# A change to a kernel

A Trainium2 kernel in Tile. Each change is traced through the code before it is run; then its result is given, and at the end why.

## The inputs

From the reference program:

~~~python
D_MODEL = 1024
BATCH = 1
SEQ = 1024
DEPTH = 2
N_MEM = 256
D_MAIN = D_MODEL
N_POOL_GROUPS = 4
POOL_WINDOWS = (2, 4, 8, 16)
POOL_GROUP = D_MAIN // N_POOL_GROUPS
FOX_HEADS = 16
FOX_HEAD_DIM = D_MAIN // FOX_HEADS
MEM_HEADS = 4
MEM_HEAD_DIM = 128
D_MEM = MEM_HEADS * MEM_HEAD_DIM
D_MIX = D_MAIN + D_MEM
D_IN = 2 * D_MIX
N_A = DEPTH // 2
N_B = DEPTH - N_A
Q_BLOCK = 128
ALPHA = (2 * DEPTH) ** 0.25
BETA = (8 * DEPTH) ** -0.25
LN_EPS = 1e-5
kernel_name = "yoco_pool_fox_memory_deepnorm"
_drawn_inputs = setup_inputs
def setup_inputs(seed: int = 0) -> dict:
    key = jax.random.key(seed)
    ks = jax.random.split(key, 12)
    x = jax.random.normal(ks[0], (BATCH, SEQ, D_MODEL), jnp.float32)
    mem = jax.random.normal(ks[1], (BATCH, N_MEM, D_MODEL), jnp.float32)
    w_in = jax.random.normal(ks[2], (DEPTH, D_MODEL, D_IN), jnp.float32) * D_MODEL ** -0.5
    w_mem_kv = jax.random.normal(ks[3], (DEPTH, D_MODEL, 2 * D_MEM), jnp.float32) * D_MODEL ** -0.5
    w_out = jax.random.normal(ks[4], (DEPTH, D_MIX, D_MODEL), jnp.float32) * (D_MIX ** -0.5 * BETA)
    ln_g = 1.0 + 0.02 * jax.random.normal(ks[5], (DEPTH, D_MODEL), jnp.float32)
    ln_b = 0.02 * jax.random.normal(ks[6], (DEPTH, D_MODEL), jnp.float32)
    pool_w = jax.random.normal(ks[7], (N_A, N_POOL_GROUPS, POOL_GROUP, POOL_GROUP), jnp.float32) * POOL_GROUP ** -0.5
    pool_scale = 1.0 + 0.1 * jax.random.normal(ks[8], (N_A, D_MAIN), jnp.float32)
    w_kv_shared = jax.random.normal(ks[9], (D_MODEL, 2 * D_MAIN + FOX_HEADS), jnp.float32) * D_MODEL ** -0.5
    b_forget = jax.random.uniform(ks[10], (FOX_HEADS,), jnp.float32, 1.0, 5.0)
    return {"x": x, "mem": mem, "w_in": w_in, "w_mem_kv": w_mem_kv, "w_out": w_out,
            "ln_g": ln_g, "ln_b": ln_b, "pool_w": pool_w, "pool_scale": pool_scale,
            "w_kv_shared": w_kv_shared, "b_forget": b_forget}
def setup_inputs(seed=0):
    import zlib
    import numpy as np
    out = dict(_drawn_inputs(seed))
    spreads = {}
    factors = {'mem': 3.305,
     'w_mem_kv': 3.125,
     'pool_scale': 4.015,
     'b_forget': 22.04,
     'w_kv_shared': 3.273}
    for name, (base, spread) in spreads.items():
        noise = np.random.default_rng([zlib.crc32(name.encode()), seed]).standard_normal(out[name].shape)
        drawn = base * np.exp(spread * noise) if base else spread * noise
        out[name] = __import__('jax').numpy.asarray(drawn.astype(out[name].dtype))
    for name, factor in factors.items():
        out[name] = (out[name] * factor).astype(out[name].dtype)
    return out
~~~

## The kernel

This version passes the check below.

~~~python
from contextlib import ExitStack
from itertools import islice
import concourse.bass as bass
import concourse.tile as tile
from concourse import mybir
from concourse._compat import with_exitstack
from concourse.masks import make_identity
F32 = mybir.dt.float32
F32R = mybir.dt.float32r
BF16 = mybir.dt.bfloat16
F16 = mybir.dt.float16
I32 = mybir.dt.int32
AF = mybir.ActivationFunctionType
ALU = mybir.AluOpType
AX = mybir.AxisListType
P = 128
S = 1024
D = 1024
KT = D // P
ST = S // P
NH = 512
HEADS = 16
MH = 4
NMEM = 256
WINDOWS = (2, 4, 8, 16)
ALPHA = 4.0 ** 0.25
LN_EPS = 1e-5
MSCALE = 128.0 ** -0.5
NEG = -1.0e30
FW = 256 + HEADS
PE = mybir.EngineType.PE
FRAC = (0.4, 0.6)
LAG = 4
APART = 6 * NH
PSCALE = 2.0 ** 15
SHARE = (1,1,1,1,1,1,1,1)
class Fill:
    def __init__(self):
        self.units, self.left, self.due = [], 0, 0
    def add(self, units, cols):
        self.units.append(units)
        self.left += cols
    def pump(self, cols):
        self.due += cols
        while self.due > 0 and self.units:
            n = next(self.units[0], None)
            if n is None:
                self.units.pop(0)
            else:
                self.due -= n
                self.left -= n
        if not self.units:
            self.due = self.left = 0
def run(units):
    for _ in units:
        pass
@with_exitstack
def trunk_kernel(ctx, tc, x, xT, memT, win, wk, wv0, wv, wmk, wmv, wout, poolw, pscale, lng, lnb, bforget, out):
    nc = tc.nc
    const = ctx.enter_context(tc.tile_pool(name="const", bufs=1))
    pool = ctx.enter_context(tc.tile_pool(name="pool", bufs=2))
    small = ctx.enter_context(tc.tile_pool(name="small", bufs=4))
    psum = ctx.enter_context(tc.tile_pool(name="psum", bufs=2, space=bass.MemoryType.PSUM))
    for _ in range(4):
        nc.vector.memset(small.tile([P, 8], F32, tag="edge", name="edge"), 0.0)
    dram = ctx.enter_context(tc.tile_pool(name="dram", bufs=1, space=bass.MemoryType.DRAM))
    count, low = [0], [False]
    since = [0]
    warm = pool.tile([P, NH], BF16, tag="w", name="warm", bufs=6)
    nc.vector.memset(warm, 0.0)
    idle = psum.tile([P, NH], F32, tag="O", name="idle", bufs=1)
    for _ in range(9):
        nc.tensor.matmul(idle, warm[:, :P], warm, start=True, stop=True)
    def nm(tag):
        count[0] += 1
        return f"{tag}{count[0]}"
    def sb(shape, tag, bufs, dt=F32, where=None):
        return (where or pool).tile(shape, dt, tag=tag, name=nm(tag), bufs=bufs)
    def ps(shape, tag, bufs):
        return psum.tile(shape, F32, tag=tag, name=nm(tag), bufs=bufs)
    def G(shape=(P, S), dt=F32):
        return sb(list(shape), "G", 4, dt)
    def T(shape=(P, S), dt=F32R):
        return sb(list(shape), "T", 6, dt)
    def MK(shape, dt=F32R):
        return sb(list(shape), "MK", 4, dt)
    def raw(shape):
        return sb(list(shape), "raw", 3)
    def wt(shape):
        return sb(list(shape), "w", 6, F32R)
    def tiny(n, dt=F32):
        return small.tile([P, n], dt, tag=f"s{n}{dt}", name=nm("s"))
    def w_slots(tags, where):
        def tiles(k):
            tag, bufs = tags[k]
            if tag == "w":
                return [[wt([P, NH]) for _ in range(2)] for _ in range(2)]
            if tag == "MK":
                pair = [MK([P, 2, NH]) for _ in range(2)]
            elif tag == "PG":
                pair = [sb([P, 2, NH], "P", 4, F32R), sb([P, 2, NH], "G", 4, F32R)]
            else:
                pair = [sb([P, 2, NH], tag, bufs, F32R, where) for _ in range(2)]
            return [[t[:, j, :] for j in range(2)] for t in pair]
        return tiles
    def hi_lo(hi, lo, src):
        nc.scalar.copy(hi, src)
        nc.vector.tensor_tensor(lo, src, hi.bitcast(F32), ALU.subtract)
    def split_w(src_dram, shape):
        r = raw(shape)
        nc.sync.dma_start(r, src_dram)
        h, l = wt(shape), wt(shape)
        if low[0]:
            nc.gpsimd.tensor_scalar(h, r, 1.0, 1.0, ALU.mult, ALU.mult)
        else:
            nc.scalar.copy(h, r)
        (nc.gpsimd if low[0] else nc.vector).tensor_tensor(l, r, h.bitcast(F32), ALU.subtract)
        return h, l
    ident = const.tile([P, P], F32, name="ident")
    make_identity(nc, ident)
    invc = const.tile([P, 16], F32, name="invc")
    for t in range(16):
        nc.vector.memset(invc[:, t : t + 1], 1.0 / (t + 1))
    psc = const.tile([P, 8], F32, name="psc")
    pschalf = const.tile([P, 8], F32, name="pschalf")
    edge = const.tile([P, 40], F32, name="edge")
    nc.vector.memset(edge, 0.0)
    def mm3(acc, terms):
        for i, (a, b) in enumerate(terms):
            nc.tensor.matmul(acc, a, b, start=i == 0, stop=i == len(terms) - 1)
    def slab(pieces_dram, XH, XL, evac, banks=("pj", 3)):
        accs = [ps([P, NH], *banks) for _ in range(2)]
        for pc in range(2):
            ready = isinstance(pieces_dram, list)
            h, l = pieces_dram[pc] if ready else split_w(pieces_dram[pc], [P, 4, P])
            for n in range(2):
                for k in range(4):
                    kt = pc * 4 + k
                    for i, (a, b) in enumerate(((h, XH), (h, XL), (l, XH))):
                        nc.tensor.matmul(
                            accs[n], a[:, k, :], b[:, kt, n * NH : (n + 1) * NH],
                            start=kt == 0 and i == 0, stop=kt == KT - 1 and i == 2,
                        )
                        if kt == KT - 1 and i == 2:
                            evac(slice(n * NH, (n + 1) * NH), accs[n])
                        since[0] += NH
                        yield NH
    SLAB = 48 * NH
    def gate(acc, dst):
        nc.scalar.activation(dst, acc, AF.Tanh, scale=0.5)
        nc.vector.scalar_tensor_tensor(dst, dst, 1.0, acc, ALU.add, ALU.mult)
    def mem_kv(l):
        mh = [T([P, 4, NMEM]) for _ in range(2)]
        ml = [T([P, 4, NMEM]) for _ in range(2)]
        for q in range(4):
            r = raw([P, 2, NMEM])
            nc.sync.dma_start(r, memT[:, 2 * q : 2 * q + 2, :])
            hi_lo(mh[q // 2][:, 2 * (q % 2) : 2 * (q % 2) + 2, :], ml[q // 2][:, 2 * (q % 2) : 2 * (q % 2) + 2, :], r)
        kh, kl = MK([P, MH, NMEM]), MK([P, MH, NMEM])
        vh, vl = MK([P, 2, NH]), MK([P, 2, NH])
        for h in range(MH):
            acc = ps([P, NH], "pj", 3)
            for pc in range(2):
                a, b = split_w(wmk[l, h, pc], [P, 4, P])
                for k in range(4):
                    for i, (w, m) in enumerate(((a, mh), (a, ml), (b, mh))):
                        nc.tensor.matmul(
                            acc[:, :NMEM], w[:, k, :], m[pc][:, k, :],
                            start=pc == 0 and k == 0 and i == 0, stop=pc == 1 and k == 3 and i == 2,
                        )
            hi_lo(kh[:, h, :], kl[:, h, :], acc[:, :NMEM])
        accs = [ps([P, NH], "pj", 3) for _ in range(2)]
        for kt in range(KT):
            a, b = split_w(wmv[l, kt], [P, NH])
            for i, (m, w) in enumerate(((mh, a), (ml, a), (mh, b))):
                for mt in range(2):
                    nc.tensor.matmul(
                        accs[mt], m[kt // 4][:, kt % 4, mt * P : (mt + 1) * P], w,
                        start=kt == 0 and i == 0, stop=kt == KT - 1 and i == 2,
                    )
        for mt in range(2):
            hi_lo(vh[:, mt, :], vl[:, mt, :], accs[mt])
        return kh, kl, vh, vl
    def transposes(src, n, dst_h, dst_l, view=lambda t: t):
        for g in range((n + 3) // 4):
            m = min(4, n - 4 * g)
            t = ps([P, 4, P], "T", 2)
            for j in range(m):
                nc.tensor.transpose(t[:, j, :], src[:, (4 * g + j) * P : (4 * g + j + 1) * P], ident)
            hi_lo(dst_h(g, m), dst_l(g, m), view(t[:, :m, :]))
        since[0] = 0
    def gate_units(w_dram, dst, XH, XL):
        return slab(w_dram, XH, XL, lambda cols, acc: gate(acc, dst[:, cols]))
    def mem_attention(l, XH, XL, kv, qtile, ytile, yd):
        kh, kl, vh, vl = kv
        qs = []
        for h in range(MH):
            qh, ql = qtile(), qtile()
            run(slab(win[l, 8 + h], XH, XL, lambda cols, acc: hi_lo(qh[:, cols], ql[:, cols], acc)))
            qs.append((qh, ql))
        ys, gs = [ytile() for _ in range(MH)], [G() for _ in range(MH)]
        pt, fill = {}, Fill()
        for h in range(MH):
            fill.add(gate_units(win[l, 20 + h], gs[h], XH, XL), SLAB)
        def probs(i):
            p = sb([P, MH, NMEM], "P", 4)
            m, ms, sm, r = tiny(MH), tiny(MH), tiny(MH), tiny(MH)
            for hp in range(2):
                lg = ps([P, 2, NMEM], "L", 2)
                for j in range(2):
                    h = 2 * hp + j
                    qh, ql = (t[:, i * P : (i + 1) * P] for t in qs[h])
                    mm3(lg[:, j, :], ((qh, kh[:, h, :]), (qh, kl[:, h, :]), (ql, kh[:, h, :])))
                two = slice(2 * hp, 2 * hp + 2)
                nc.vector.tensor_reduce(m[:, two], lg, AX.X, ALU.max, negate=True)
                nc.vector.tensor_scalar(ms[:, two], m[:, two], MSCALE, None, ALU.mult)
                for j in range(2):
                    h = 2 * hp + j
                    nc.scalar.activation(
                        p[:, h, :], lg[:, j, :], AF.Exp, bias=ms[:, h : h + 1], scale=MSCALE, accum_out=sm[:, h : h + 1],
                    )
            nc.vector.reciprocal(r, sm)
            for h in range(MH):
                nc.vector.tensor_scalar(p[:, h, :], p[:, h, :], r[:, h : h + 1], 0.5, ALU.mult, ALU.mult)
            return p
        def turn(i, p):
            if i % 2 == 0:
                pt[i // 2] = [[T([P, 4, 2 * P]) for _ in range(2)] for _ in range(2)]
            th, tl = pt[i // 2]
            o = slice((i % 2) * P, (i % 2) * P + P)
            transposes(
                p.rearrange("p h m -> p (h m)"), 2 * MH, lambda g, m: th[g][:, :m, o], lambda g, m: tl[g][:, :m, o],
            )
        def values(c, h):
            acc = ps([P, 2 * P], "O", 1)
            terms = []
            for mt in range(2):
                a, b = vh[:, mt, h * P : (h + 1) * P], vl[:, mt, h * P : (h + 1) * P]
                th, tl = (t[h // 2][:, 2 * (h % 2) + mt, :] for t in pt[c])
                terms += [(a, th), (a, tl), (b, th)]
            mm3(acc, terms)
            nc.vector.tensor_copy(ys[h][:, c * 2 * P : (c + 1) * 2 * P], acc)
        last = None
        with tc.manual_schedule(engines={PE}):
            for t in range(ST + 2):
                part = fill.left / (5 * max(1, ST - t))
                if t < ST:
                    p = probs(t)
                fill.pump(part)
                for h in range(MH):
                    if t >= 3 and t % 2 == 1:
                        values((t - 3) // 2, h)
                    fill.pump(part if h < 3 else 0)
                if last is not None:
                    turn(t - 1, last)
                fill.pump(part)
                last = p if t < ST else None
                if t == ST - 1:
                    fill.pump(float("inf"))
        for h in range(MH):
            nc.vector.tensor_tensor(ys[h], ys[h], gs[h], ALU.mult)
            nc.sync.dma_start(yd[:, h, :], ys[h])
    def out_proj(l, wtile, yd, resid, XH, XL, dst):
        gb = []
        for v in (lng, lnb):
            t = sb([P, D], "P", 4)
            nc.sync.dma_start(t, v[l].partition_broadcast(P))
            gb.append(t)
        ws = [{}, {}]
        for kk in (4, 5, 0, 1, 2, 3):
            for nh in range(2):
                h, lo = wtile(len(ws[0]) + len(ws[1]))
                for j in range(2):
                    r = raw([P, NH])
                    nc.sync.dma_start(r, wout[l, nh, 2 * kk + j])
                    hi_lo(h[j], lo[j], r)
                ws[nh][kk] = (h, lo)
        for sp in range(ST // 2):
            accs = [[ps([P, NH], *bank) for _ in range(2)] for bank in (("pj", 3), ("L", 2))]
            for c in (2, 0, 1):
                src, yh, yl = T([P, 4, 2 * P], F32), T([P, 4, 2 * P]), T([P, 4, 2 * P])
                nc.sync.dma_start(src, yd[c, :, :, sp * 2 * P : (sp + 1) * 2 * P])
                hi_lo(yh, yl, src)
                for a in range(2):
                    for nh in range(2):
                        for k in range(4):
                            kt = 4 * c + k
                            wh, wl = (w[kt % 2] for w in ws[nh][kt // 2])
                            for i, (y, w) in enumerate(((yh, wh), (yh, wl), (yl, wh))):
                                nc.tensor.matmul(
                                    accs[a][nh], y[:, k, a * P : (a + 1) * P], w,
                                    start=kt == 8 and i == 0, stop=kt == 7 and i == 2,
                                )
            for a in range(2):
                s = 2 * sp + a
                rows = slice(s * P, (s + 1) * P)
                z = G()
                nc.sync.dma_start(z, resid[rows, :])
                stats = tiny(12)
                for nh in range(2):
                    zn = z[:, nh * NH : (nh + 1) * NH]
                    nc.vector.scalar_tensor_tensor(zn, zn, ALPHA, accs[a][nh], ALU.mult, ALU.add)
                    nc.vector.bn_stats(stats[:, 6 * nh : 6 * nh + 6], zn)
                mv, v, sd, r, t = tiny(2), tiny(1), tiny(1), tiny(1), tiny(1)
                nc.vector.bn_aggr(mv, stats.rearrange("p (a b) -> p a b", a=2))
                nc.vector.tensor_scalar(v, mv[:, 1:2], LN_EPS, None, ALU.add)
                nc.scalar.activation(sd, v, AF.Sqrt)
                nc.vector.reciprocal(r, sd)
                nc.vector.tensor_scalar(t, r, r, v, ALU.mult, ALU.mult)
                nc.vector.tensor_scalar(t, t, -0.5, 1.5, ALU.mult, ALU.add)
                nc.vector.tensor_tensor(r, r, t, ALU.mult)
                for cols in (slice(0, NH), slice(NH, D)) if s == ST - 1 else (slice(0, D),):
                    nc.vector.scalar_tensor_tensor(z[:, cols], z[:, cols], mv[:, 0:1], gb[0][:, cols], ALU.subtract, ALU.mult)
                for cols in (slice(0, NH), slice(NH, D)) if s == ST - 1 else (slice(0, D),):
                    nc.vector.scalar_tensor_tensor(z[:, cols], z[:, cols], r, gb[1][:, cols], ALU.mult, ALU.add)
                    nc.sync.dma_start(dst[rows, cols], z[:, cols])
                if XH is not None:
                    transposes(
                        z, KT,
                        lambda g, m: XH[:, 4 * g : 4 * g + m, rows], lambda g, m: XL[:, 4 * g : 4 * g + m, rows],
                    )
    XH, XL = (sb([P, KT, S], "A", 2, F32R) for _ in range(2))
    def load_x(kt, parts=1):
        r = T(dt=F32)
        for i in range(parts):
            cols = slice(i * S // parts, (i + 1) * S // parts)
            nc.sync.dma_start(r[:, cols], xT[kt, :, cols])
            hi_lo(XH[:, kt, cols], XL[:, kt, cols], r[:, cols])
    first = [[split_w(win[0, 0, 0], [P, 4, P])], []]
    load_x(0, 2)
    first[1].append(split_w(win[0, 1, 0], [P, 4, P]))
    for kt in range(1, 4):
        load_x(kt)
    for f in range(2):
        first[f].append(split_w(win[0, f, 1], [P, 4, P]))
    for kt in range(4, KT):
        load_x(kt)
    nc.sync.dma_start(psc, pscale)
    nc.vector.tensor_scalar(pschalf, psc, 0.5, None, ALU.mult)
    x1 = dram.tile([S, D], F32, name="x1")
    y0d = dram.tile([3, P, 4, S], F32, name="y0d")
    y1d = dram.tile([3, P, 4, S], F32, name="y1d")
    with tc.tile_pool(name="in0", bufs=1) as in0:
        def bt():
            return sb([P, S], "B", 8, F32R, in0)
        def pool_group(g):
            w = WINDOWS[g]
            pms = []
            for f in (2 * g, 2 * g + 1):
                u = sb([P, S], "P", 4)
                run(slab(
                    first[f] if g == 0 else win[0, f], XH, XL, lambda cols, acc: nc.scalar.copy(u[:, cols], acc),
                    ("L", 2) if f == 1 else ("pj", 3),
                ))
                cur, sh = u, 1
                while sh < w:
                    nxt = G()
                    nc.vector.tensor_tensor(nxt[:, sh:], cur[:, sh:], cur[:, : S - sh], ALU.add)
                    nc.vector.tensor_copy(nxt[:, :sh], cur[:, :sh])
                    cur, sh = nxt, 2 * sh
                pm = G()
                nc.vector.scalar_tensor_tensor(pm[:, w - 1 :], cur[:, w - 1 :], 1.0 / w, u[:, w - 1 :], ALU.mult, ALU.subtract)
                nc.vector.tensor_tensor(pm[:, : w - 1], cur[:, : w - 1], invc[:, : w - 1], ALU.mult)
                nc.vector.tensor_tensor(pm[:, : w - 1], pm[:, : w - 1], u[:, : w - 1], ALU.subtract)
                ph, pl = T(), T()
                hi_lo(ph, pl, pm)
                pms.append((ph, pl))
            r = raw([P, 2, 2 * P])
            nc.sync.dma_start(r, poolw[g])
            wh, wl = (MK([P, 2, 2 * P]) for _ in range(2))
            hi_lo(wh, wl, r)
            ys = []
            for f in (2 * g, 2 * g + 1):
                y = sb([P, S], "Y", 4, F32, in0)
                run(gate_units(win[0, 12 + f], y, XH, XL))
                ys.append(y)
            for d in range(2):
                f = 2 * g + d
                for n in range(2):
                    acc = ps([P, NH], "pj", 3)
                    terms = []
                    for ct in range(2):
                        a, b = wh[:, ct, d * P : (d + 1) * P], wl[:, ct, d * P : (d + 1) * P]
                        ph, pl = (t[:, n * NH : (n + 1) * NH] for t in pms[ct])
                        terms += [(a, ph), (a, pl), (b, ph)]
                    mm3(acc, terms)
                    yn = ys[d][:, n * NH : (n + 1) * NH]
                    nc.vector.scalar_tensor_tensor(yn, acc, pschalf[:, f : f + 1], yn, ALU.mult, ALU.mult)
                nc.sync.dma_start(y0d[f // 4, :, f % 4, :], ys[d])
        pool_group(0)
        kv = mem_kv(0)
        mem_attention(0, XH, XL, kv, bt, lambda: sb([P, S], "Y", 4, F32, in0), y0d[2])
        for g in range(1, 4):
            pool_group(g)
        XH1, XL1 = (sb([P, KT, S], "A", 2, F32R) for _ in range(2))
        wtags = [("MK", 4)] * 2 + [("W", 4)] * 2 + [("B", 8)] * 4 + [("Y", 4)] * 2 + [("PG", 0), ("w", 0)]
        out_proj(0, w_slots(wtags, in0), y0d, x, XH1, XL1, x1)
    XH, XL = XH1, XL1
    with tc.tile_pool(name="in1", bufs=1) as in1:
        def xy():
            return sb([P, S], "B", 10, F32R, in1)
        def vt(shape, dt=F32R):
            return sb(shape, "V", 4, dt, in1)
        kv = mem_kv(1)
        mem_attention(1, XH, XL, kv, xy, lambda: vt([P, S], F32), y1d[2])
        cumn = const.tile([P, ST * HEADS], F32, name="cumn")
        cumd = dram.tile([HEADS, S], F32, name="cumd")
        fg = G((P, 8, ST * HEADS))
        flog = fg[:, 0, :]
        def values_of(u):
            m, e, sc, un = (tiny(1) for _ in range(4))
            nc.vector.tensor_reduce(m, u, AX.X, ALU.max, apply_absolute_value=True)
            nc.vector.tensor_scalar(m, m, 2.0 ** -100, None, ALU.max)
            nc.vector.tensor_scalar(e.bitcast(I32), m.bitcast(I32), 0x7F800000, None, ALU.bitwise_and)
            nc.vector.reciprocal(sc, e)
            nc.vector.tensor_scalar(sc, sc, 2.0 ** 14, None, ALU.mult)
            un = unscale[:, len(done) : len(done) + 1]
            done.append(0)
            nc.vector.tensor_scalar(un, e, 2.0 ** -15 / PSCALE, None, ALU.mult)
            two = MK([P, ST, 2, P], F16)
            by_tile = u.rearrange("p (s t) -> p s t", s=ST)
            nc.scalar.activation(two[:, :, 0, :], by_tile, AF.Copy, scale=sc)
            nc.vector.scalar_tensor_tensor(two[:, :, 1, :], by_tile, sc, two[:, :, 0, :], ALU.mult, ALU.subtract)
            v = vt([P, 2, 2 * ST, 64], F16)
            for b in range(2):
                nc.sync.dma_start_transpose(v[:, b, :, :], two[64 * b : 64 * b + 64].rearrange("p s e t -> p (s e t)"))
            return v, un
        unscale, done = const.tile([P, 8], F32, name="unscale"), []
        toks, first_vs = [], []
        def v_turned():
            for pr in range(2):
                u = MK([P, S], F32)
                for g in range(2):
                    t = ps([P, 4, P], "T", 2)
                    for j in range(4):
                        nc.tensor.transpose(t[:, j, :], toks[g][:, j, pr * P : (pr + 1) * P], ident)
                    nc.scalar.copy(u[:, g * NH : (g + 1) * NH], t.rearrange("p s q -> p (s q)"))
                    yield
                first_vs.append(values_of(u))
        def v_first():
            wh, wl = [MK([P, 4, FW]) for _ in range(2)], [MK([P, 4, FW]) for _ in range(2)]
            toks.extend(T([P, 4, 2 * P], F32) for _ in range(2))
            for kt in range(KT):
                r = raw([P, FW])
                nc.sync.dma_start(r, wv0[kt // 2, :, kt % 2, :])
                hi_lo(wh[kt // 4][:, kt % 4, :], wl[kt // 4][:, kt % 4, :], r)
            for s in range(ST):
                acc = ps([P, NH], "pj", 3)
                for kt in range(KT):
                    a, b = XH[:, kt, s * P : (s + 1) * P], XL[:, kt, s * P : (s + 1) * P]
                    h, l = wh[kt // 4][:, kt % 4, :], wl[kt // 4][:, kt % 4, :]
                    for i, (u, w) in enumerate(((a, h), (a, l), (b, h))):
                        nc.tensor.matmul(acc[:, :FW], u, w, start=kt == 0 and i == 0, stop=kt == KT - 1 and i == 2)
                        yield FW
                nc.scalar.copy(toks[s // 4][:, s % 4, :], acc[:, : 2 * P])
                nc.vector.tensor_tensor(flog[:, s * HEADS : (s + 1) * HEADS], acc[:, 2 * P : FW], bfb, ALU.add)
        def forget_gates():
            n = ST * HEADS
            a, e, z, q, acc, lf, cum = (fg[:, j, :] for j in range(1, 8))
            lp = a
            nc.vector.tensor_scalar(a, flog, -1.0, None, ALU.mult)
            nc.vector.tensor_tensor(a, a, flog, ALU.max)
            nc.scalar.activation(e, a, AF.Exp, scale=-1.0)
            nc.vector.tensor_scalar(z, e, 2.0, None, ALU.add)
            nc.vector.reciprocal(z, z)
            nc.vector.tensor_tensor(z, z, e, ALU.mult)
            nc.vector.tensor_tensor(q, z, z, ALU.mult)
            nc.vector.tensor_scalar(acc, q, 1.0 / 17, 1.0 / 15, ALU.mult, ALU.add)
            for k in (13, 11, 9, 7, 5, 3, 1):
                nc.vector.tensor_tensor(acc, acc, q, ALU.mult)
                nc.vector.tensor_scalar(acc, acc, 1.0 / k, None, ALU.add)
            nc.vector.scalar_tensor_tensor(lp, acc, 2.0, z, ALU.mult, ALU.mult)
            nc.vector.tensor_scalar(lf, flog, 0.0, None, ALU.min)
            nc.vector.tensor_tensor(lf, lf, lp, ALU.subtract)
            tr = G((P, 2, P))
            tri, ones = tr[:, 0, :], tr[:, 1, :]
            nc.gpsimd.memset(ones, 1.0)
            nc.gpsimd.affine_select(tri, ones, [[1, P]], ALU.is_ge, 0.0, base=0, channel_multiplier=-1)
            yield
            ca = ps([P, 2 * P], "O", 1)
            nc.tensor.matmul(ca[:, :n], tri, lf, start=True, stop=False)
            for d in range(1, ST):
                nc.tensor.matmul(ca[:, d * HEADS : n], ones, lf[:, : n - d * HEADS], start=False, stop=d == ST - 1)
            nc.vector.tensor_copy(cum, ca[:, :n])
            nc.vector.tensor_scalar(cumn, cum, -1.0, None, ALU.mult)
            yield
            t = ps([P, 4, P], "T", 2)
            nc.tensor.transpose(t[:, 0, :], cum, ident)
            rows = tr[:, 0, :]
            nc.vector.tensor_copy(rows, t[:, 0, :])
            for i in range(ST):
                nc.sync.dma_start(cumd[:, i * P : (i + 1) * P], rows[i * HEADS : (i + 1) * HEADS, :])
            yield
        pairs = {}
        def qk_units(p):
            halves = (slice(0, 64), slice(64, P)), (slice(64, P), slice(0, 64))
            ks, ws = ([xy() for _ in range(2)] for _ in range(2))
            def k_evac(cols, acc):
                for t, w, (own, other) in zip(ks, ws, halves):
                    nc.scalar.copy(t[own, cols], acc[own, :])
                    nc.vector.tensor_tensor(t[other, cols], acc[own, :], t[own, cols].bitcast(F32), ALU.subtract)
                    for to, of in ((own, other), (other, own)):
                        nc.sync.dma_start(w[to, cols].bitcast(F32), t[of, cols].bitcast(F32))
            yield from slab(wk[p], XH, XL, k_evac)
            qs = [xy() for _ in range(2)]
            def q_evac(cols, acc):
                for t, (own, other) in zip(qs, halves):
                    nc.scalar.activation(t[own, cols], acc[own, :], AF.Copy, scale=-0.125)
                    nc.vector.scalar_tensor_tensor(
                        t[other, cols], acc[own, :], -0.125, t[own, cols].bitcast(F32), ALU.mult, ALU.subtract,
                    )
            yield from slab(win[1, p], XH, XL, q_evac)
            pairs[p] = list(zip(qs, ks, ws))
        def pair_units(p):
            if p >= 2:
                u = MK([P, S], F32)
                yield from slab(wv[p - 2], XH, XL, lambda cols, acc: nc.scalar.copy(u[:, cols], acc))
                vs = values_of(u)
            yield from qk_units(p)
            pairs[p].append(first_vs[p] if p < 2 else vs)
        def start_units(own, following):
            yield from islice(own, 48)
            yield from v_first()
            gates = forget_gates()
            next(gates)
            for _ in v_turned():
                yield from islice(own, 6)
            yield from own
            next(gates)
            yield from islice(following, 9)
            next(gates)
            yield from islice(following, 39)
        def forget_rows(hd):
            R = sb([P, S], "R", 2, F32, in1)
            nc.sync.dma_start(R, cumd[hd].partition_broadcast(P))
            return R
        def probs(hd, i, R, sums, behind):
            q, kx, ky = pairs[hd // 2][hd % 2]
            L = (i + 1) * P
            qs = slice(i * P, L)
            p = sb([P, S], "P", 4)
            nc.gpsimd.tensor_scalar(p[:, :L], R[:, :L], 1.0, cumn[:, i * HEADS + hd : i * HEADS + hd + 1], ALU.mult, ALU.add)
            nc.gpsimd.affine_select(p[:, qs], p[:, qs], [[-1, P]], ALU.is_ge, -NEG, base=0, channel_multiplier=1)
            m = tiny(2)
            top = -NEG
            parts = [(0, L)] if L <= NH else [(0, 384), (384, L)] if L == 640 else [(0, NH), (NH, L)]
            for n, (lo, up) in enumerate(parts):
                lg = ps([P, NH], "L", 2)[:, : up - lo]
                mm3(lg, ((q[:, qs], kx[:, lo:up]), (q[:, qs], ky[:, lo:up])))
                nc.vector.tensor_tensor_reduce(p[:, lo:up], lg, p[:, lo:up], 1.0, top, ALU.add, ALU.min, m[:, n : n + 1])
                top = m[:, n : n + 1]
            behind()
            es = []
            for n, (lo, up) in enumerate(parts):
                e = ps([P, NH], "T", 2)[:, : up - lo]
                nc.scalar.activation(
                    e, p[:, lo:up], AF.Exp, bias=top, scale=-1.0, accum_out=sums[:, n, hd % 2, i : i + 1],
                )
                es.append((lo, up, e))
            return hd, i, es, sums
        def halves(hd, i, es, sums):
            L, r = (i + 1) * P, tiny(1)
            one, two = (sums[:, n, hd % 2, i : i + 1] for n in range(2))
            if len(es) == 2:
                nc.vector.tensor_scalar(r, one, two, 1.0 / PSCALE, ALU.add, ALU.mult)
            else:
                nc.vector.tensor_scalar(r, one, 1.0 / PSCALE, None, ALU.mult)
            nc.vector.reciprocal(r, r)
            pair = sb([P, 2 * S], "P", 4, F16)
            for lo, up, e in es:
                nc.scalar.activation(pair[:, lo:up], e, AF.Copy, scale=r)
                nc.vector.scalar_tensor_tensor(pair[:, L + lo : L + up], e, r, pair[:, lo:up], ALU.mult, ALU.subtract)
            return hd, i, pair
        pt = {}
        def turn(hd, i, two):
            n = 2 * i + 2
            pt[hd, i] = T([P, 2 * ST, P], F16)
            nc.sync.dma_start_transpose(pt[hd, i][:, :n, :], two[:, : n * P])
        def values(hd, c, o):
            (v, _), b = pairs[hd // 2][2], hd % 2
            acc = ps([P, 2 * P], "O", 1)
            for i in (2 * c, 2 * c + 1):
                mm3(
                    acc[:, (i % 2) * P : (i % 2) * P + P],
                    [
                        (v[:, b, 2 * j : 2 * j + 2, :].rearrange("p e d -> p (e d)"), pt[hd, i][:, e * (i + 1) + j, :])
                        for j in range(i + 1) for e in range(2)
                    ],
                )
            own, other = slice(64 * b, 64 * b + 64), slice(64 - 64 * b, P - 64 * b)
            oc = o[own, c * 2 * P : (c + 1) * 2 * P]
            nc.scalar.copy(oc, acc[other, :])
            nc.vector.tensor_tensor(oc, acc[own, :], oc, ALU.add)
        bfb = const.tile([P, HEADS], F32, name="bfb")
        nc.sync.dma_start(bfb, bforget.partition_broadcast(P))
        def pair_out(pr, o, g):
            if g is not None:
                nc.vector.scalar_tensor_tensor(o, o, pairs[pr][2][1], g, ALU.mult, ALU.mult)
            else:
                nc.vector.tensor_scalar(o, o, pairs[pr][2][1], None, ALU.mult)
            nc.sync.dma_start(y1d[pr // 4, :, pr % 4, :], o)
        def late_gate(pr):
            o, g = sb([P, S], "R", 2, F32, in1), G()
            nc.sync.dma_start(o, y1d[pr // 4, :, pr % 4, :])
            yield from gate_units(win[1, 12 + pr], g, XH, XL)
            nc.gpsimd.tensor_tensor(o, o, g, ALU.mult)
            nc.sync.dma_start(y1d[pr // 4, :, pr % 4, :], o)
        def fox(following):
            fill, past, fresh = Fill(), [None] * LAG, [None]
            gs = {}
            def gate_ahead(pr):
                gs[pr] = G()
                fill.add(gate_units(win[1, 12 + pr], gs[pr], XH, XL), SLAB)
            for hd in range(HEADS + 1):
                pr, b = divmod(hd, 2)
                if hd < HEADS:
                    if b == 0:
                        o, sums = G(), sb([P, 4 * ST], "sums", 2, F32, small).rearrange("p (n b i) -> p n b i", n=2, b=2)
                        if 0 < pr < 7:
                            fill.add(pair_units(pr + 1), 3 * SLAB)
                        for ahead in {0: (0, 1), 2: (2,), 4: (4,), 7: (7,)}.get(pr, ()):
                            gate_ahead(ahead)
                        if pr == 0:
                            fill.add(following, SLAB)
                        for late in (3, 5, 6) if pr == 7 else ():
                            fill.add(late_gate(late), SLAB)
                    R = forget_rows(hd)
                for i in range(ST if hd < HEADS else LAG):
                    ahead = sum(SHARE[i:]) + (sum(SHARE) if b == 0 else 0) + (sum(SHARE[:LAG]) if pr == 7 else 0)
                    part = fill.left * SHARE[i] / (ahead if hd < HEADS else sum(SHARE[i:LAG]))
                    new, split = None, []
                    def behind():
                        if fresh[0]:
                            split.append(halves(*fresh[0]))
                            fresh[0] = None
                    if hd < HEADS:
                        new = (hd, i, o)
                        fresh[0] = probs(hd, i, R, sums, behind)
                    else:
                        behind()
                    fill.pump(part * FRAC[0])
                    for what in split:
                        turn(*what)
                    older = past[0]
                    if older and older[1] % 2:
                        values(older[0], older[1] // 2, older[2])
                        if older[0] % 2 and older[1] == ST - 1:
                            pair_out(older[0] // 2, older[2], gs.get(older[0] // 2))
                    fill.pump(part * (1 - FRAC[0]))
                    past = past[1:] + [new]
                if b and pr < 7 or hd == HEADS:
                    fill.pump(float("inf"))
        with tc.manual_schedule(engines={PE}):
            own, following = pair_units(0), pair_units(1)
            run(start_units(own, following))
            low[0] = True
            fox(following)
            low[0] = False
        wtags = [("MK", 4)] * 2 + [("V", 4)] + [("B", 10)] * 5 + [("R", 2), ("V", 4), ("PG", 0), ("w", 0)]
        out_proj(1, w_slots(wtags, in1), y1d, x1, None, None, out)
_INS = [
    "x", "xT", "memT", "win", "wk", "wv0", "wv", "wmk", "wmv", "wout", "poolw", "pscale", "lng", "lnb", "bforget",
]
_OUT = (S, D)
def _layout(x, mem, w_in, w_mem_kv, w_out, ln_g, ln_b, pool_w, pool_scale, w_kv_shared, b_forget):
    import numpy as np
    c = np.ascontiguousarray
    def slabs(w):
        n = w.shape[1] // P
        return c(w.reshape(2, 4, P, n, P).transpose(3, 0, 2, 1, 4))
    x2 = np.asarray(x)[0]
    w_in, w_mem_kv, w_out = np.asarray(w_in), np.asarray(w_mem_kv), np.asarray(w_out)
    wkv = np.asarray(w_kv_shared)
    vcols = wkv[:, D : 2 * D]
    first = np.concatenate([vcols[:, :256], wkv[:, 2 * D :]], axis=1)
    first = c(first.reshape(4, 2, P, FW).transpose(0, 2, 1, 3))
    return {
        "x": c(x2),
        "xT": c(x2.T.reshape(KT, P, S)),
        "memT": c(np.asarray(mem)[0].T.reshape(KT, P, NMEM).transpose(1, 0, 2)),
        "win": np.stack([slabs(w_in[l]) for l in range(2)]),
        "wk": slabs(wkv[:, :D]),
        "wv0": first,
        "wv": slabs(vcols)[2:],
        "wmk": np.stack([slabs(w_mem_kv[l][:, :512]) for l in range(2)]),
        "wmv": np.stack([c(w_mem_kv[l][:, 512:].reshape(KT, P, NH)) for l in range(2)]),
        "wout": np.stack([c(w_out[l].reshape(12, P, 2, NH).transpose(2, 0, 1, 3)) for l in range(2)]),
        "poolw": c(np.asarray(pool_w)[0].reshape(4, 2, P, 256).transpose(0, 2, 1, 3)),
        "pscale": c(np.asarray(pool_scale)[0].reshape(8, P).T),
        "lng": c(np.asarray(ln_g)),
        "lnb": c(np.asarray(ln_b)),
        "bforget": c(np.asarray(b_forget)),
    }
def kernel(**inputs):
    import numpy as _np
    import concourse.bacc as _bacc
    import concourse.tile as _tile
    from concourse import mybir as _mybir
    from concourse.bass_utils import run_bass_kernel_spmd as _run
    nc = _bacc.Bacc("TRN2", target_bir_lowering=False, num_devices=1, dynamic_dma_scratch_size=1024)
    laid = _layout(**inputs)
    arrays, args = {}, []
    for name in _INS:
        a = laid[name]
        arrays[f"in_{name}_dram"] = a
        args.append(nc.dram_tensor(f"in_{name}_dram", a.shape, _mybir.dt.from_np(a.dtype), kind="ExternalInput").ap())
    args.append(nc.dram_tensor("out_0_dram", _OUT, F32, kind="ExternalOutput").ap())
    with _tile.TileContext(nc) as tc:
        trunk_kernel(tc, *args)
    r = _run(nc, [arrays], core_ids=[0])
    return _np.asarray(r.results[0]["out_0_dram"]).reshape(1, S, D)
~~~

## The check

Each version is built for the chip and then run in the instruction-level simulator with its race detector on. The run must end, and the outputs must be finite and agree with the reference within bounds. A version can fail by a data race, a semaphore race, a deadlock, NaN or inf, wrong values, a read of memory that it has not written, or a refusal by the build. The simulator fills memory that was never written with NaN and refuses most reads of bytes that still belong to an earlier tile. Tile gives a tile its slot at its first write; tiles of one tag take their slots in the order in which the code first writes them, while other ready work may be reordered; a deadlock over slots is found when the kernel is built. The race detector takes semaphore waits and drains, with what follows from them, as order. Queue order serves between TensorE's matmuls and transposes, except in the row-tile case below; on another engine it does not order a compute instruction's write after an earlier compute instruction's read, whatever the distance. It also counts as data races, when nothing orders them, two engines on one PSUM bank and 32-partition quadrant, reads included; two matmuls from different row tiles of one tiling mode into one bank and quadrant; and two Pool instructions in which different Q7 cores both read or both write the same 16 partitions, the cores being counted from each operand's start partition. A wait on an engine's compute instruction covers its earlier compute instructions. Most reads of SBUF or PSUM bytes last written under another tensor's name are refused, padding included.

## Change 1, to the kernel above

~~~diff
--- before.py
+++ after.py
@@ -403,7 +403,6 @@
             return sb(shape, "V", 4, dt, in1)
         kv = mem_kv(1)
         mem_attention(1, XH, XL, kv, xy, lambda: vt([P, S], F32), y1d[2])
-        cumn = const.tile([P, ST * HEADS], F32, name="cumn")
         cumd = dram.tile([HEADS, S], F32, name="cumd")
         fg = G((P, 8, ST * HEADS))
         flog = fg[:, 0, :]
@@ -482,7 +481,6 @@
             for d in range(1, ST):
                 nc.tensor.matmul(ca[:, d * HEADS : n], ones, lf[:, : n - d * HEADS], start=False, stop=d == ST - 1)
             nc.vector.tensor_copy(cum, ca[:, :n])
-            nc.vector.tensor_scalar(cumn, cum, -1.0, None, ALU.mult)
             yield
             t = ps([P, 4, P], "T", 2)
             nc.tensor.transpose(t[:, 0, :], cum, ident)
@@ -539,15 +537,14 @@
             L = (i + 1) * P
             qs = slice(i * P, L)
             p = sb([P, S], "P", 4)
-            nc.gpsimd.tensor_scalar(p[:, :L], R[:, :L], 1.0, cumn[:, i * HEADS + hd : i * HEADS + hd + 1], ALU.mult, ALU.add)
-            nc.gpsimd.affine_select(p[:, qs], p[:, qs], [[-1, P]], ALU.is_ge, -NEG, base=0, channel_multiplier=1)
+            nc.gpsimd.affine_select(R[:, qs], R[:, qs], [[-1, P]], ALU.is_ge, -NEG, base=0, channel_multiplier=1)
             m = tiny(2)
             top = -NEG
             parts = [(0, L)] if L <= NH else [(0, 384), (384, L)] if L == 640 else [(0, NH), (NH, L)]
             for n, (lo, up) in enumerate(parts):
                 lg = ps([P, NH], "L", 2)[:, : up - lo]
                 mm3(lg, ((q[:, qs], kx[:, lo:up]), (q[:, qs], ky[:, lo:up])))
-                nc.vector.tensor_tensor_reduce(p[:, lo:up], lg, p[:, lo:up], 1.0, top, ALU.add, ALU.min, m[:, n : n + 1])
+                nc.vector.tensor_tensor_reduce(p[:, lo:up], lg, R[:, lo:up], 1.0, top, ALU.add, ALU.min, m[:, n : n + 1])
                 top = m[:, n : n + 1]
             behind()
             es = []
@@ -577,7 +574,7 @@
             pt[hd, i] = T([P, 2 * ST, P], F16)
             nc.sync.dma_start_transpose(pt[hd, i][:, :n, :], two[:, : n * P])
         def values(hd, c, o):
-            (v, _), b = pairs[hd // 2][2], hd % 2
+            (v, un), b = pairs[hd // 2][2], hd % 2
             acc = ps([P, 2 * P], "O", 1)
             for i in (2 * c, 2 * c + 1):
                 mm3(
@@ -589,16 +586,16 @@
                 )
             own, other = slice(64 * b, 64 * b + 64), slice(64 - 64 * b, P - 64 * b)
             oc = o[own, c * 2 * P : (c + 1) * 2 * P]
-            nc.scalar.copy(oc, acc[other, :])
-            nc.vector.tensor_tensor(oc, acc[own, :], oc, ALU.add)
+            nc.scalar.activation(oc, acc[other, :], AF.Copy, scale=un[own])
+            nc.vector.scalar_tensor_tensor(oc, acc[own, :], un[own], oc, ALU.mult, ALU.add)
         bfb = const.tile([P, HEADS], F32, name="bfb")
         nc.sync.dma_start(bfb, bforget.partition_broadcast(P))
-        def pair_out(pr, o, g):
+        def pair_out(pr, c, o, g):
+            cols = slice(c * 2 * P, (c + 1) * 2 * P)
             if g is not None:
-                nc.vector.scalar_tensor_tensor(o, o, pairs[pr][2][1], g, ALU.mult, ALU.mult)
-            else:
-                nc.vector.tensor_scalar(o, o, pairs[pr][2][1], None, ALU.mult)
-            nc.sync.dma_start(y1d[pr // 4, :, pr % 4, :], o)
+                nc.gpsimd.tensor_tensor(o[:, cols], o[:, cols], g[:, cols], ALU.mult)
+            if c == 0:
+                nc.sync.dma_start(y1d[pr // 4, :, pr % 4, :], o)
         def late_gate(pr):
             o, g = sb([P, S], "R", 2, F32, in1), G()
             nc.sync.dma_start(o, y1d[pr // 4, :, pr % 4, :])
@@ -626,6 +623,7 @@
                             fill.add(late_gate(late), SLAB)
                     R = forget_rows(hd)
                 for i in range(ST if hd < HEADS else LAG):
+                    tile_of = ST - 1 - i
                     ahead = sum(SHARE[i:]) + (sum(SHARE) if b == 0 else 0) + (sum(SHARE[:LAG]) if pr == 7 else 0)
                     part = fill.left * SHARE[i] / (ahead if hd < HEADS else sum(SHARE[i:LAG]))
                     new, split = None, []
@@ -634,18 +632,18 @@
                             split.append(halves(*fresh[0]))
                             fresh[0] = None
                     if hd < HEADS:
-                        new = (hd, i, o)
-                        fresh[0] = probs(hd, i, R, sums, behind)
+                        new = (hd, tile_of, o)
+                        fresh[0] = probs(hd, tile_of, R, sums, behind)
                     else:
                         behind()
                     fill.pump(part * FRAC[0])
                     for what in split:
                         turn(*what)
                     older = past[0]
-                    if older and older[1] % 2:
+                    if older and older[1] % 2 == 0:
                         values(older[0], older[1] // 2, older[2])
-                        if older[0] % 2 and older[1] == ST - 1:
-                            pair_out(older[0] // 2, older[2], gs.get(older[0] // 2))
+                        if older[0] % 2:
+                            pair_out(older[0] // 2, older[1] // 2, older[2], gs.get(older[0] // 2))
                     fill.pump(part * (1 - FRAC[0]))
                     past = past[1:] + [new]
                 if b and pr < 7 or hd == HEADS:
~~~

### Trace

1. The diff, hunk by hunk.
 - Const tile `cumn` [128,128] F32 goes, with its `tensor_scalar` write in `forget_gates`.
 - `probs`: the Pool `tensor_scalar` into `p` goes; `affine_select` now works in place on `R[:, qs]`; `tensor_tensor_reduce` reads `R`. Tags R and P, banks L.
 - `values`: takes `un`, scales both PSUM reads by `un[own]`, tag O into `o` (tag G).
 - `pair_out`: takes `c`, multiplies 256 columns of `o` by `g` on Pool, stores at `c == 0`.
 - `fox`: `tile_of = 7 - i`; `values` fires on even tiles; `pair_out` fires at every even tile of the odd head.

2. Removed `cumn`: does anything still read it? Its only reader was the deleted `tensor_scalar`. `cum` is still written by `tensor_copy(cum, ca[:, :n])` and still goes to `cumd`. In a row, `cumn` is one constant added to all keys, and `top` is the row minimum of the same quantity, so `exp(top - p)` loses it on both sides. For precision, the forget biases are 22 to 110, so `lf` is close to 0 and `R` is small beside the logits. The values hold.

3. In-place mask on `R`: does one tile's mask reach another tile's read? Trip 0 has tile 7: cols 896:1024 masked, 0:1024 read. Trip 1 has tile 6: 768:896 masked, 0:896 read, which leaves out the block masked before. Trip 4 has tile 3: 384:512 masked, 0:512 read. Trip 7 has tile 0: 0:128 masked and read. No read includes an old mask, because the order descends. The Pool write of 768:896 follows VectorE's read of 0:1024 by tile 7, a write after a read between engines on one tile, for which semaphores are generated. Each head reloads `R` through `forget_rows(hd)`.

4. `p` is now first written by `tensor_tensor_reduce`, over parts that cover 0:L, and the Exp reads those same parts. For L=640 the parts are 0:384 and 384:640; both are written. Inputs are `lg` in PSUM and `R` in SBUF, one PSUM tensor, which the Trainium skill's PSUM page permits for VectorE. In tag P the order is still p, pair, p, pair.

5. Tag R, 2 slots: `R` is now released by a VectorE read that depends on a TensorE matmul. Can TensorE wait on itself? Pair 7: R14 at trip 0, late 3's `o` near trip 5 (R13 free), R15 at trip 8 (R14's last matmul is trip 7, earlier in PE order), late 5's `o` near trip 10 (late 3's gate finished). Each slot awaited is freed by earlier PE work. This closes.

6. Lag and tag T. Trip k probes tile 7-k; `turn` comes at k+1; `values` uses the entry of four trips ago. Tile 6 is trip 1, so `values(hd, 3, o)` runs at trip 5, when tiles 7 and 6 were turned at trips 1 and 2. The last is tile 0, trip 7, used at trip 3 of the next head. The old order fired at the same trips, so tag T's 6 slots carry the same lifetimes.

7. `values` operands. `un` is a column of `unscale`, so `un[own]` is [64,1] SBUF F32. `o[own]` holds head b's 64 dims, which are partitions 64b:64b+64 of `u` and of `un`, so the factor is right for both the high and the low part. The ACTIVATE takes a per-partition scale, as `AF.Copy, scale=sc` does elsewhere. In `scalar_tensor_tensor`, `acc[own]`, `un[own]` and `oc` start on one partition. `un` is a power of two, so no rounding is added.

8. `pair_out` engine and store: Pool reads and writes SBUF only, F32. The store at c=0 comes after c=3,2,1, and pair 6 still stores at trip 3 of head 14, before `late_gate(6)` is pumped. Pairs 3, 5 and 6 get `g` None and need no multiply.

9. `g` is now read earlier. Formerly its first read was trip 3 of the next pair, after `fill.pump(float("inf"))`. Now c=3 reads `g[:, 768:1024]` at trip 5 of the odd head, trip 13 of the pair. Has the gate generator written those columns in code order by then?
 - Pair 0: gates 0 and 1 are first in `fill`, 3 slabs in all, 144 units over 16 trips, 9 a trip. Gate 0's 48 units end in trip 5. Written.
 - Pair 1: gate 1 was emptied in pair 0. Written.
 - Pair 7: gate 7 is first of 4 slabs over 20 trips; it ends near trip 5. Written.
 - Pair 2: `fill.add(pair_units(pr + 1), 3 * SLAB)` comes before `gate_ahead(2)`. The queue is 144 units (v, k, q slabs) and then 48 of gate 2, 192 over 16 trips, 12 a trip.

10. Pair 2 by hand. With `part = fill.left * SHARE[i] / ahead`, trip 0 gives 192/16 = 12. Before the `values` call of trip 13, 13*12 + 0.4*12 = 160.8, so 161 units have run, of which gate 2 has 17. In `slab` the units go pc0 n0 (1-12), pc0 n1 (13-24), pc1 n0 (25-36), pc1 n1 (37-48), and `evac` fires at 36 for cols 0:512 and at 48 for cols 512:1024. At 17 neither has fired. `gs[2] = G()` exists since the pair's first trip, so `gs.get(2)` is a tile rather than None, and `nc.gpsimd.tensor_tensor(o[:, cols], o[:, cols], g[:, cols], ALU.mult)` reads cols 768:1024 of a tile that no instruction has written.

11. Trip 15, c=2: 184.8 gives 185 units, gate 2 at 41. Cols 0:512 are written; 512:768 are not. The read is again of unwritten columns. c=1 and c=0 fall in pair 3, after the infinite pump, and are sound. Pair 4 has the same queue (`pair_units(5)` and then gate 4), so it repeats both.

12. Could dependency tracking put the gate's write ahead of that read? Dependencies follow code order. The `tanh` into `dst[:, cols]` comes later in the trace, so it would be ordered after the Pool read as a write after a read, never before it. No schedule repairs it. A tile gets its slot at its first write, and this read precedes it; the bytes it meets are those of an earlier G tile.

13. Weighing: masks, dropped constant, scaling, lag and slots close. The one fault is certain on every schedule: in pairs 2 and 4, Pool reads gate columns before anything fills them. A refused read of memory not written, or still another tile's, is the first form expected; the builder stopping on the read before the slot exists, as a refusal or a slot deadlock, is less likely. Finite wrong values would need that read to be let through.

Verdict before the run: it reads memory that it has not written, or goes out of bounds (chance of passing: 4 in 100).

### Result

The version read memory that it had not written, or went out of bounds.

~~~text
RuntimeError: Attempt to read data for sbuf tensor G1325_7389 (id: 977) accessed memory that's potentially conflicting with
  - G983_5889 (line 78, id: 758)
~~~

## Trying a fix

Steps 9 to 11 found this fault. `G1325_7389` is likely the gate tile of pair 2, whose columns Pool reads unwritten while `G983_5889`, an earlier G tile, still owns bytes there. A repair must queue gates 2 and 4 ahead of `pair_units`, keeping the early multiply.

~~~diff
--- before.py
+++ after.py
@@ -614,8 +614,8 @@
                     if b == 0:
                         o, sums = G(), sb([P, 4 * ST], "sums", 2, F32, small).rearrange("p (n b i) -> p n b i", n=2, b=2)
+                        for ahead in {0: (0, 1), 2: (2,), 4: (4,), 7: (7,)}.get(pr, ()):
+                            gate_ahead(ahead)
                         if 0 < pr < 7:
                             fill.add(pair_units(pr + 1), 3 * SLAB)
-                        for ahead in {0: (0, 1), 2: (2,), 4: (4,), 7: (7,)}.get(pr, ()):
-                            gate_ahead(ahead)
                         if pr == 0:
                             fill.add(following, SLAB)
~~~

At 12 units a trip, gates 2 and 4 end with trip 3, well before the read of trip 13. In tag G the new gate joins only the previous pair's `o` and gate, and those end at trip 3, before the next `o` at trip 5: four slots suffice. The next pair's B tiles come later, when more slots are free. The remaining risk is a fault hidden until now, such as the ACTIVATE whose scale and input start on different partitions. Chance of passing: 84 in 100.

The patched version passed the check.

The run confirms that with gates 2 and 4 queued first the patched version passes; it was not run on a chip. The patch cures the fault: the gate is now traced before its first read, and the early multiply at every `c` stays. It gives up only the old place of gates 2 and 4 behind the next pair's units. The forecast's "must" is too strict: any order that traces all 48 units of the gate before the read of trip 13 would put the gate's writes first. The forecast's "the previous pair's `o` and gate" is false for pair 4, because pair 3 has no gate tile in `gs`.

## Why change 1 failed

The deciding rule, that most reads of bytes last written under another tensor's name are refused, is a stated rule of the check, and dependencies follow code order. Before the change, pairs 2 and 4 read their gates only at trip 3 of the next pair, after `fill.pump(float("inf"))` had emptied the queue.

The code settles the chip (not run): columns 512:1024 of `o` in pair 2 would be multiplied by stale bytes and stored.

The trace in hindsight. The trace's forecast was right. Steps 10 and 11 decided it, and both recount correctly.

Step 9 has one false clause: "Formerly its first read was trip 3 of the next pair, after `fill.pump(float("inf"))`". That holds for pairs 0, 1, 2 and 4. For pair 7 the read came at trip 3 of head 16, before the only infinite pump left; what protected it was gate 7 standing first in the queue, at 9.6 units a trip.

The result settles step 13's doubt between a build refusal and a refused read. The patched version's pass, with the other hunks unchanged, supports steps 2 to 8, though no run tested them one by one. That pair 4 repeats the fault follows from the code; no run shows it alone.

To carry over. When a change moves a consumer earlier in a kernel whose producer is a generator pumped in shares, count the units pumped before the new read and compare them with the unit at which the needed columns are written, for each pair whose queue order differs.
